# A change to a kernel

A Trainium2 kernel in raw Bass. Each change is traced through the code before it is run; then its result is given, and at the end why.

## The inputs

From the reference program:

~~~python
D_MODEL = 2048
BATCH = 1
SEQ = 256
DEPTH = 1
D_POOL = D_MODEL // 2
POOL_WINDOWS = (2, 4, 8, 16)
POOL_GROUPS = len(POOL_WINDOWS)
POOL_GW = D_POOL // POOL_GROUPS
D_HGRN = D_MODEL // 2
HGRN_HEAD_DIM = 128
HGRN_HEADS = D_HGRN // HGRN_HEAD_DIM
CHUNK = 64
D_IN = D_POOL + 4 * D_HGRN + 2 * D_MODEL
D_FF = ((8 * D_MODEL // 3 + 127) // 128) * 128
CONV_WIDTH = 3
PLE_DIM = 256
EPS = 1e-6
kernel_name = "hybrid_pool_hgrn2_gated_block"
_drawn_inputs = setup_inputs
def setup_inputs(seed: int = 0) -> dict:
    key = jax.random.key(seed)
    ks = jax.random.split(key, 24)
    f32 = jnp.float32
    def nrm(k, shape, scale):
        return jax.random.normal(k, shape, f32) * scale
    L = DEPTH
    return {
        "x": nrm(ks[0], (BATCH, SEQ, D_MODEL), 1.0),
        "p": nrm(ks[1], (DEPTH, BATCH, SEQ, PLE_DIM), 1.0),
        "ln_mix_w": 1.0 + nrm(ks[2], (L, D_MODEL), 0.02),
        "w_in": nrm(ks[3], (L, D_MODEL, D_IN), D_MODEL ** -0.5),
        "pool_mix_w": nrm(ks[4], (L, POOL_GROUPS, POOL_GW, POOL_GW), POOL_GW ** -0.5),
        "pool_scale": 1.0 + nrm(ks[5], (L, D_POOL), 0.02),
        "hgrn_lb_logits": nrm(ks[6], (DEPTH + 1, D_HGRN), 0.1),
        "hgrn_norm_w": 1.0 + nrm(ks[7], (L, D_HGRN), 0.02),
        "w_branch_a": nrm(ks[8], (L, D_POOL, D_MODEL), D_POOL ** -0.5),
        "w_branch_b": nrm(ks[9], (L, D_HGRN, D_MODEL), D_HGRN ** -0.5),
        "w_out": nrm(ks[10], (L, D_MODEL, D_MODEL), D_MODEL ** -0.5),
        "ln_ffn_w": 1.0 + nrm(ks[11], (L, D_MODEL), 0.02),
        "w_up": nrm(ks[12], (L, D_MODEL, 2 * D_FF), D_MODEL ** -0.5),
        "conv_w": nrm(ks[13], (L, CONV_WIDTH, 2 * D_FF), CONV_WIDTH ** -0.5),
        "conv_b": nrm(ks[14], (L, 2 * D_FF), 0.01),
        "w_down": nrm(ks[15], (L, D_FF, D_MODEL), D_FF ** -0.5),
        "ln_ple_w": 1.0 + nrm(ks[16], (L, D_MODEL), 0.02),
        "w_ple_gate": nrm(ks[17], (L, D_MODEL, D_MODEL), D_MODEL ** -0.5),
        "w_ple": nrm(ks[18], (L, PLE_DIM, D_MODEL), PLE_DIM ** -0.5),
        "ln_final_w": 1.0 + nrm(ks[19], (D_MODEL,), 0.02),
    }
def setup_inputs(seed=0):
    import zlib
    import numpy as np
    out = dict(_drawn_inputs(seed))
    spreads = {}
    factors = {'ln_mix_w': 3.473,
     'pool_scale': 59.1,
     'hgrn_norm_w': 78.232,
     'ln_ffn_w': 14.316,
     'conv_b': 27.988,
     'ln_ple_w': 200.0,
     'ln_final_w': 24.504,
     'w_ple_gate': 22.832,
     'p': 8.0,
     'w_ple': 8.0}
    for name, (base, spread) in spreads.items():
        noise = np.random.default_rng([zlib.crc32(name.encode()), seed]).standard_normal(out[name].shape)
        drawn = base * np.exp(spread * noise) if base else spread * noise
        out[name] = __import__('jax').numpy.asarray(drawn.astype(out[name].dtype))
    for name, factor in factors.items():
        out[name] = (out[name] * factor).astype(out[name].dtype)
    return out
~~~

## The kernel

This version passes the check below. Parts that the changes do not touch are left out, as marked.

~~~python
from contextlib import ExitStack
import concourse.bass as bass
import numpy as np
from concourse import mybir
ALU = mybir.AluOpType
ACT = mybir.ActivationFunctionType
AX_X = mybir.AxisListType.X
F32 = mybir.dt.float32
F32R = mybir.dt.float32r
I32 = mybir.dt.int32
P = 128
SEQ = 256
TB = SEQ // P
D = 2048
KD = D // P
# ... lines 16 to 23 left out
KF = D_FF // P
PLE = 256
EPS = 1e-6
NCOL = 512
NQ = D // NCOL
FW = NCOL // 2
# ... lines 30 to 32 left out
RING = 4
LEAD = RING - 1
UK = KD // 2
# ... lines 36 to 49 left out
COL_Q, COL_F, COL_I, COL_G = (D_POOL + j * D_HGRN for j in range(4))
COL_GA = D_POOL + 4 * D_HGRN
COL_GB = COL_GA + D
PROJ = [c + NCOL * g for g in range(2) for c in (COL_Q, COL_F, COL_I, COL_G)] + [0, NCOL]
# ... lines 54 to 71 left out
def chunk_end(c):
# ... lines 73 to 78 left out
    if c < C_DOWN:
        return up_slot(c - C_UP)
    if c < C_GATE:
        return down_slot(c - C_DOWN)
# ... lines 83 to 89 stand in the diff
    + [(level_slot(g, l) + 2, f"prod{g}.{l}") for g in range(2) for l in range(1, 9)]
    + [(PV[g], f"pv{g}") for g in range(2)]
    + [(OBT[g], f"obT{g}") for g in range(2)]
    + [(END[8 + g] + 1 + 2 * k, f"{('band', 'mix')[k]}{g}") for g in range(2) for k in range(2)]
# ... lines 94 to 99 left out
AUX = {name: a for a, (_, name) in enumerate(AUX_USES)}
AUX_AT = {}
for _slot, _name in AUX_USES:
    AUX_AT.setdefault(_slot, []).append(_name)
assert len(AUX) == len(AUX_USES)
VECS = [("ln_mix", KD), ("ln_ffn", KD), ("ln_ple", KD), ("pool_scale", 8), ("hgrn_norm", 8), ("lb", 16)]
VCOL = {}
_n = 0
for _name, _rows in VECS:
    VCOL[_name] = _n
# ... lines 110 to 112 left out
SPLIT_TB = 3
# ... lines 114 to 116 left out
def build(nc, x, p, ln_mix_w, w_in, pool_mix_w, pool_scale, hgrn_lb_logits, hgrn_norm_w, w_branch_a,
          w_branch_b, w_out, ln_ffn_w, w_up, conv_w, conv_b, w_down, ln_ple_w, w_ple_gate, w_ple,
          ln_final_w, ident_c, levels_c, band_c, out):
    with ExitStack() as ctx:
        def sem(name):
            return ctx.enter_context(nc.semaphore(name))
        def sb(name, shape, dt=F32, where=ctx):
            return where.enter_context(nc.sbuf_tensor(name, shape, dt))
        ident = sb("ident", [P, P])
# ... lines 126 to 135 left out
        junk = sb("junk", [P, NCOL])
        warm = sb("warm", [P, TB * 4])
        sb("fill", [P, FILL])
        x_tok = sb("x_tok", [P, TB, D])
        xT_hi = sb("xT_hi", [P, KD, SEQ], F32R)
        xT_lo = sb("xT_lo", [P, KD, SEQ], F32R)
        raw = sb("raw", [P, RING, 2, NCOL])
        w_hi = sb("w_hi", [P, RING, 2, NCOL], F32R)
        w_lo = sb("w_lo", [P, RING, 2, NCOL], F32R)
# ... lines 145 to 166 left out
        mrows = sb("mrows", [KD, P], F32, hg)
# ... lines 168 to 171 left out
        mT_hi = sb("mT_hi", [P, KD, SEQ], F32R, mg)
        mT_lo = sb("mT_lo", [P, KD, SEQ], F32R, mg)
# ... lines 174 to 177 left out
        aT_hi = sb("aT_hi", [P, KF, SEQ], F32R, ffn)
        aT_lo = sb("aT_lo", [P, KF, SEQ], F32R, ffn)
        up_tmp = ExitStack()
        z_tok = sb("z_tok", [P, TB, NCOL], F32, up_tmp)
        cv = sb("cv", [P, 4, SEQ], F32, up_tmp)
        act_sig = sb("act_sig", [P, 2, SEQ], F32, up_tmp)
        act = sb("act", [P, 2, SEQ], F32, up_tmp)
        up_tmp.close()
        p_tok = sb("p_tok", [P, TB, PLE], F32, ffn)
        pT_hi = sb("pT_hi", [P, 2, SEQ], F32R, ffn)
        pT_lo = sb("pT_lo", [P, 2, SEQ], F32R, ffn)
# ... lines 189 to 193 left out
        main = ctx.enter_context(nc.psum_tensor("main", [P, 2, TB, NCOL], F32))
        aux = ctx.enter_context(nc.psum_tensor("aux", [P, 2, 2 * NCOL], F32))
        raw_full = [sem(f"raw_full{r}") for r in range(RING)]
        hi_full = sem("hi_full")
# ... lines 198 to 204 stand in the diff
            sem, ("vec_ready", "cvec_ready", "lb_ready", "scan_keep_set", "half_set"))
        xT_hi_ready, xT_ready = map(sem, ("xT_hi_ready", "xT_ready"))
        tok_ready = sem("tok_ready")
        qT_ready, sig_f, gate_lin, gate_f, log_f, b_ready = map(
            sem, ("qT_ready", "sig_f", "gate_lin", "gate_f", "log_f", "b_ready"))
        arg_ready, dec_ready, qk_ready = map(sem, ("arg_ready", "dec_ready", "qk_ready"))
        arg_part = sem("arg_part")
        sc_zero, sc_ready, scX_ready = map(sem, ("sc_zero", "sc_ready", "scX_ready"))
        v_ready, g_sig, g_ready = map(sem, ("v_ready", "g_sig", "g_ready"))
        o_ready, o_sq, o_sum, o_ms, o_root, o_rstd, o_gated, o_normed = map(
            sem, ("o_ready", "o_sq", "o_sum", "o_ms", "o_root", "o_rstd", "o_gated", "o_normed"))
        obT_hi_ready, obT_ready = map(sem, ("obT_hi_ready", "obT_ready"))
        dT_ready, yaT_hi_ready, yaT_ready = map(sem, ("dT_ready", "yaT_hi_ready", "yaT_ready"))
        gates_ready, gated, m_ready, mT_hi_ready, mT_ready = map(
            sem, ("gates_ready", "gated", "m_ready", "mT_hi_ready", "mT_ready"))
        x_new, sq_ready, ms_sum, ms_ready, root_ready, rstd_ready = map(
            sem, ("x_new", "sq_ready", "ms_sum", "ms_ready", "root_ready", "rstd_ready"))
        z_ready, conv0, conv1, conv2, sig_u, prod_u, act_ready, aT_hi_ready, aT_ready = map(
            sem, ("z_ready", "conv0", "conv1", "conv2", "sig_u", "prod_u", "act_ready", "aT_hi_ready", "aT_ready"))
        pT_hi_ready, pT_ready, sig_ready, emb_ready, y_pre = map(
            sem, ("pT_hi_ready", "pT_ready", "sig_ready", "emb_ready", "y_pre"))
        gate_done, ple_done, end_sq, base_sum, base_ready, end_ms, end_root, end_rstd = map(
            sem, ("gate_done", "ple_done", "end_sq", "base_sum", "base_ready", "end_ms", "end_root", "end_rstd"))
        y_low, y_high = sem("y_low"), sem("y_high")
        newton = sem("newton")
        def row_tiles(w):
            return w[0].rearrange("(k p) n -> p k n", p=P)
        w_in_v, w_a_v, w_b_v, w_out_v = map(row_tiles, (w_in, w_branch_a, w_branch_b, w_out))
        w_up_v, w_down_v, w_pg_v, w_ple_v = map(row_tiles, (w_up, w_down, w_ple_gate, w_ple))
        def aux_flat(name):
            return aux[:, AUX[name] % 2, :]
        def aux_blocks(name, n=4):
            return aux[:, AUX[name] % 2, 0:n * SEQ].rearrange("p (b t) -> p b t", t=SEQ)
        def aux_arrived(eng, name, it=None):
            eng.wait_ge(aux_ready, plus(AUX[name] + 1, 2, it))
        def chunk_done(eng, c, it=None):
            eng.wait_ge(units_done, plus(chunk_end(c), 2 * UK, it))
        def main_acc(c, tb, width=NCOL):
            return main[:, c % 2, tb, 0:width]
        def width_of(u, it):
            return 2 * LAST_FW if it is None and DOWN - UK + LEAD <= u < DOWN else NCOL
        def cols(n):
            return slice(n * NCOL, (n + 1) * NCOL)
# ... lines 248 to 255 left out
        def _(sp):
            def slot_split(u, it=None):
                if u >= RING:
                    sp.wait_ge(lo_full, plus(u - RING + 1, 2 * UK, it))
            def rows(u, w, k, col):
                slot_split(u)
                n = min(2, w.shape[1] - k)
                sp.dma_start(raw[:, u % RING, 0:n, :], w[:, k:k + n, col:col + NCOL]).then_inc(raw_full[u % RING], 32)
            def up_unit(u, k, col, width, it=None):
                def src(c):
                    at = slice(c, c + width) if it is None else bass.ds(it * (2 * FW) + c, width)
                    return w_up_v[:, k:k + 2, at]
                slot_split(u, it)
# ... lines 269 to 281 stand in the diff
                    sp.dma_start(levels[:], levels_c).then_inc(late_in, 16)
                    sp.dma_start(band[:], band_c).then_inc(late_in, 16)
                    sp.dma_start(mixw[:].rearrange("p g a n -> p (g a) n"),
                                 pool_mix_w[0].rearrange("g (a p) n -> p (g a) n", p=P)).then_inc(late_in, 16)
            u = MIX
            for n in range(NQ):
                for w, k, col in ((w_in_v, UK, COL_GA), (w_in_v, UK, COL_GB), (w_a_v, UB, 0), (w_b_v, UB, 0)):
# ... lines 289 to 295 left out
            for i in range(UK):
                up_unit(UP + i, 2 * i, 0, FW)
            with sp.Fori(0, UP_PAIRS) as it:
                for j in (1, 2):
                    for i in range(UK):
                        up_unit(UP + j * UK + i, 2 * i, j * FW, FW, it)
            for i in range(UK):
                up_unit(DOWN - UK + i, 2 * i, (NUP - 1) * FW, LAST_FW)
            u = DOWN
            for n in range(NQ):
                for i in range(UD):
                    rows(u, w_down_v, 2 * i, n * NCOL)
                    u += 1
                    if n == 0 and i == 10:
                        sp.wait_ge(aT_ready, NUP)
                        sp.dma_start(p_tok[:], p[0, 0].rearrange("(b p) n -> p b n", p=P)).then_inc(p_in, 16)
            for n in range(NQ):
                for i in range(UK):
                    rows(u, w_pg_v, 2 * i, n * NCOL)
                    u += 1
                    if n == 0 and i == 5:
                        sp.wait_ge(units_done, GATE)
                        sp.dma_start(lnf[:], ln_final_w.rearrange("(a n) -> a n", a=1).to_broadcast([P, D])).then_inc(lnf_in, 16)
# ... lines 319 to 321 left out
            def send(tb, at):
                sp.dma_start(out_v[:, tb, at], x_tok[:, tb, at]).then_inc(out_done, 16)
            sp.wait_ge(y_high, 2)
            send(0, slice(2 * NCOL, D))
            sp.wait_ge(y_low, 1)
            send(0, slice(0, 2 * NCOL))
            sp.wait_ge(y_high, 3)
            send(1, cols(2))
            sp.wait_ge(y_low, 2)
            send(1, cols(0))
            sp.wait_ge(y_high, 4)
            send(1, cols(3))
            sp.wait_ge(y_low, 3)
            send(1, cols(1))
            sp.wait_ge(out_done, 16 * 6)
        @block.tensor
        def _(pe):
# ... lines 339 to 355 left out
            def aux_released(name):
                kind, g = name.rstrip("0123456789."), name.split(".")[0][-1:]
                g = int(g) if g.isdigit() else 0
                if kind == "vec":
                    pe.wait_ge(vec_ready, 1)
# ... lines 361 to 367 stand in the diff
                    pe.wait_ge(sig_f, 2 * (g + 1))
                elif kind == "diag":
                    pe.wait_ge(sc_ready, 8 * g + 1)
# ... lines 371 to 384 left out
                elif name[:3] == "x1T":
                    pe.wait_ge(xT_ready, 4 * (NQ + g + 1))
                elif name[:3] == "x2T":
                    pe.wait_ge(xT_ready, 4 * (2 * NQ + g + 1))
# ... lines 389 to 392 left out
            def aux_begin(name):
                if AUX[name] >= 2:
                    aux_released(AUX_USES[AUX[name] - 2][1])
            def row_tile(u, c, i, n, hi, lo, k, a, tb, width=NCOL, tiles=2):
                acc = main_acc(c, tb, width)
                th = hi[:, k + a, tb * P:(tb + 1) * P]
                tl = lo[:, k + a, tb * P:(tb + 1) * P]
                wh = w_hi[:, u % RING, a, 0:width]
                wl = w_lo[:, u % RING, a, 0:width]
                first, end = i == 0 and a == 0, i == n - 1 and a == tiles - 1
                pe.matmul(acc, th, wh, start=first, stop=False)
                pe.matmul(acc, th, wl, start=False, stop=False)
                return pe.matmul(acc, tl, wh, start=False, stop=end)
# ... lines 406 to 413 stand in the diff
                    main_released(c - 2)
                unit(u, c, i, n, hi, lo, k, **more)
                for name in AUX_AT.get(u, ()):
                    side(name)
            def transposes(name, src, n=4):
                dst = aux_blocks(name)
                for b in range(n):
                    for tb in range(TB):
# ... lines 422 to 428 stand in the diff
                pe.wait_ge(const_in, 16 * 2)
                pe.transpose(aux_flat("vec")[:, 0:KD], mrows[:], ident[0:KD, 0:KD]).then_inc(aux_ready, 1)
            def other_vectors():
                pe.wait_ge(vec_in, 16 * 9)
                flat = aux_flat("cvec")
                pe.transpose(flat[:, NCOL:NCOL + NVEC - KD], vrows[:], ident[0:NVEC - KD, 0:NVEC - KD])
                for j in range(4):
                    o = j * P
                    mm = pe.transpose(flat[:, o:o + 2 * KF], crows[:, j, :], ident[0:2 * KF, 0:2 * KF])
                mm.then_inc(aux_ready, 1)
            def score_diag(g):
# ... lines 440 to 442 left out
                for h in range(4):
                    for t in range(TB):
                        o, s = (2 * h + t) * P, slice(t * P, (t + 1) * P)
                        mm = pe.matmul(flat[:, o:o + P], kT[:, h, s], qT[:, h, s], start=True, stop=True)
                mm.then_inc(aux_ready, 1)
            def score_level(g, l):
                pe.wait_ge(qk_ready, 8 * g + l)
                flat, e = aux_flat(f"prod{g}.{l}"), dec[:, l % 2, :]
                for h in range(4):
                    for t in range(TB if l < 8 else 1):
                        a = h * SEQ + t * P
# ... lines 454 to 458 left out
                        mm = pe.matmul(flat[:, o:o + n], e[:, a:a + P], right, start=True, stop=True)
                mm.then_inc(aux_ready, 1)
            def read_out(g):
# ... lines 462 to 465 left out
                for h in range(4):
# ... lines 467 to 470 left out
                    mm = pe.matmul(o, scT[:, 2 * h + 1, :], v_tok[:, 1, hc], start=False, stop=True)
                mm.then_inc(aux_ready, 1)
            def pool_means(g):
                pe.wait_ge(tok_ready, 8 + 2 * (g + 1))
                pe.wait_ge(late_in, 16 * 3)
                dst = aux_blocks(f"band{g}")
                for b in range(4):
                    w, bc = 2 * g + b // 2, slice(b * P, (b + 1) * P)
                    pe.matmul(dst[:, b, :], tok[:, 0, bc], band[:, w, 0:2 * P], start=True, stop=False)
                    mm = pe.matmul(dst[:, b, P:2 * P], tok[:, 1, bc], band[:, w, 2 * P:3 * P], start=False, stop=True)
                mm.then_inc(aux_ready, 1)
            def pool_mix(g):
                pe.wait_ge(dT_ready, g + 1)
                dst = aux_blocks(f"mix{g}")
                for b in range(4):
                    w, o = 2 * g + b // 2, (b % 2) * P
                    for a in range(2):
                        mm = pe.matmul(dst[:, b, :], mixw[:, w, a, o:o + P], dT[:, 2 * (b // 2) + a, :],
                                       start=(a == 0), stop=(a == 1))
                mm.then_inc(aux_ready, 1)
            def side(name):
                aux_begin(name)
                if name == "vec":
                    vectors()
# ... lines 495 to 502 stand in the diff
                elif name[:2] == "fT":
                    pe.wait_ge(tok_ready, 4 * int(name[2]) + 4)
                    transposes(name, tok_block(tok))
                elif name[:4] == "diag":
                    score_diag(int(name[4]))
                elif name[:4] == "prod":
                    score_level(int(name[4]), int(name[6]))
                elif name[:2] == "pv":
                    read_out(int(name[2]))
                elif name[:3] == "obT":
                    pe.wait_ge(o_normed, int(name[3]) + 1)
                    transposes(name, tok_block(o_heads))
                elif name[:4] == "band":
                    pool_means(int(name[4]))
                elif name[:3] == "mix":
                    pool_mix(int(name[3]))
                elif name[:2] == "mT":
                    pe.wait_ge(m_ready, int(name[2]) + 1)
                    transposes(name, tok_block(m_tok))
                elif name[:3] == "x1T":
                    pe.wait_ge(x_new, 2 * (int(name[3]) + 1))
                    transposes(name, x_block(int(name[3])))
                elif name[:3] == "x2T":
                    pe.wait_ge(x_new, 2 * (NQ + int(name[3]) + 1))
                    transposes(name, x_block(int(name[3])))
                elif name[:2] == "zT":
                    pe.wait_ge(z_ready, 2 * (int(name[2:]) + 1))
                    transposes(name, tok_block(z_tok), n=4 if int(name[2:]) < NUP - 1 else 2)
# ... lines 531 to 544 stand in the diff
                for k, (hi, lo, nu) in enumerate(((xT_hi, xT_lo, UK), (xT_hi, xT_lo, UK),
                                                  (yaT_hi, yaT_lo, UB), (obT_hi, obT_lo, UB))):
                    for i in range(nu):
                        if n == 0 and i == 0 and k >= 2:
                            pe.wait_ge((yaT_ready, obT_ready)[k - 2], 8)
                        chunk_unit(u, C_MIX + 4 * n + k, i, nu, hi, lo, 2 * i)
# ... lines 551 to 557 left out
            for i in range(UK):
                if i % 2 == 0:
                    pe.wait_ge(xT_ready, 4 * (NQ + i // 2 + 1))
                chunk_unit(UP + i, C_UP, i, UK, xT_hi, xT_lo, 2 * i)
            with pe.Fori(0, UP_PAIRS) as it:
                for j in (1, 2):
                    for i in range(UK):
                        unit(UP + j * UK + i, C_UP + j, i, UK, xT_hi, xT_lo, 2 * i, it=it)
# ... lines 566 to 568 left out
            for i in range(UK):
                chunk_unit(DOWN - UK + i, C_DOWN - 1, i, UK, xT_hi, xT_lo, 2 * i, width=2 * (LAST_FW))
# ... lines 571 to 577 left out
            for n in range(NQ):
                c = C_GATE + 2 * n
                for i in range(UK if n < NQ - 1 else UK - SPLIT_TB):
                    if n == 0 and i % 2 == 0:
                        pe.wait_ge(xT_ready, 4 * (2 * NQ + i // 2 + 1))
# ... lines 583 to 590 left out
            for tb in range(TB):
                for j in range(SPLIT_TB):
                    pe.wait_ge(lo_full, u + j + 1)
                    for a in range(2):
                        i = UK - SPLIT_TB + j
                        mm = row_tile(u + j, c, i, UK, xT_hi, xT_lo, 2 * i, a, tb)
                mm.then_inc(gate_done, 1)
                if tb == 0:
                    main_released(c - 1)
                pe.wait_ge(lo_full, u + SPLIT_TB + 1)
                for a in range(2):
                    mm = row_tile(u + SPLIT_TB, c + 1, 0, 1, pT_hi, pT_lo, 0, a, tb)
                mm.then_inc(ple_done, 1)
        @block.scalar
        def _(ac):
            def split_hi(u, it=None):
                if u >= UNITS:
                    return
                ac.wait_ge(raw_full[u % RING], plus(32 * (u // RING + 1), 32 * (2 * UK // RING), it))
                if u >= RING:
                    ac.wait_ge(units_done, plus(u - RING + 1, 2 * UK, it))
                w = width_of(u, it)
                ac.activation(w_hi[:, u % RING, :, 0:w], raw[:, u % RING, :, 0:w], ACT.Copy).then_inc(hi_full, 1)
            def store(c, dst, norm, done, func=ACT.Copy):
                chunk_done(ac, c)
# ... lines 616 to 624 stand in the diff
                for tb in range(TB):
                    if norm or n or tb:
                        ac.wait_ge(sq_ready, TB * (NQ * norm + n) + tb)
                    ac.activation(junk[:], x_tok[:, tb, cols(n)], ACT.Square,
                                  accum_out=ssq[:, norm, tb, n:n + 1]).then_inc(sq_ready, 1)
# ... lines 630 to 644 left out
            def hgrn(g, s):
# ... lines 646 to 650 left out
                if s == END[c] + 2:
# ... lines 652 to 654 left out
                    ac.activation(qT[:], aux_blocks(f"qT{g}"), ACT.Copy).then_inc(qT_ready, 1)
# ... lines 656 to 658 left out
                if s == END[c + 1] + 2:
                    aux_arrived(ac, f"fT{g}")
                    ac.activation(kT[:], aux_blocks(f"fT{g}"), ACT.Sigmoid, scale=-1.0).then_inc(sig_f, 1)
                    ac.activation(bT[:], aux_blocks(f"fT{g}"), ACT.Sigmoid).then_inc(sig_f, 1)
# ... lines 663 to 676 left out
                if s == level_slot(g, 8) + 3:
                    aux_arrived(ac, f"prod{g}.8")
                    src = aux_flat(f"prod{g}.8")[:, 0:NCOL].rearrange("p (h t) -> p h t", h=4)
                    ac.activation(scX[:], src, ACT.Copy).then_inc(scX_ready, 1)
                if s == PV[g] + 1:
                    aux_arrived(ac, f"pv{g}")
                    ac.activation(dec[:, 0, :], aux_flat(f"pv{g}"), ACT.Copy).then_inc(o_ready, 1)
            def pool_branch(g, s):
# ... lines 685 to 687 left out
                if s == END[8 + g] + 2:
# ... lines 689 to 691 left out
                    ac.activation(dT[:], aux_blocks(f"band{g}"), ACT.Copy).then_inc(dT_ready, 1)
            def up_post(j, i, it=None):
                nf = 2 if j < NUP - 1 else 1
                f0 = lambda f: slice(f, f + 1) if it is None else bass.ds(it * 4 + f, 1)
                if i == 0:
                    chunk_done(ac, C_UP + j, it)
                    for tb in range(TB):
                        ac.activation(z_tok[:, tb, 0:2 * nf * P], main_acc(C_UP + j, tb, 2 * nf * P), ACT.Copy,
                                      scale=rstd[:, 1, tb:tb + 1]).then_inc(z_ready, 1)
                if i == 2:
                    name = f"zT{j:02d}"
                    aux_arrived(ac, name, it)
                    for b in range(2 * nf):
                        f = 2 * j + b % nf + KF * (b // nf)
                        last_op = ac.activation(cv[:, b, :], aux_blocks(name)[:, b, :], ACT.Identity,
# ... lines 707 to 709 left out
                    ac.wait_ge(conv2, plus(j + 1, 2, it))
                    ac.activation(act_sig[:, 0:nf, :], cv[:, 0:nf, :], ACT.Sigmoid).then_inc(sig_u, 1)
                if i == 6:
                    ac.wait_ge(act_ready, plus(j + 1, 2, it))
# ... lines 714 to 728 stand in the diff
                    if s == END[8 + g] + 4:
                        hi_blocks(f"mix{g}", yaT_hi, 4 * g, VCOL["pool_scale"] + 4 * g, yaT_hi_ready)
                    if s == OBT[g] + 1:
                        hi_blocks(f"obT{g}", obT_hi, 4 * g, VCOL["hgrn_norm"] + 4 * g, obT_hi_ready)
                for n in range(NQ):
# ... lines 734 to 739 left out
                    if s == merge_slot(n, 3) + 2:
                        aux_arrived(ac, f"mT{n}")
                        ac.activation(mT_hi[:, 4 * n:4 * n + 4, :], aux_blocks(f"mT{n}"), ACT.Copy).then_inc(mT_hi_ready, 1)
                    for norm, at, name, vec in ((1, out_slot(n), f"x1T{n}", "ln_ffn"), (2, down_slot(n), f"x2T{n}", "ln_ple")):
                        if s == at + 1:
                            ac.wait_ge(x_new, 2 * (NQ * (norm - 1) + n + 1))
                            squares(norm, n)
                        if s == at + 2:
                            hi_blocks(name, xT_hi, 4 * n, VCOL[vec] + 4 * n, xT_hi_ready)
# ... lines 749 to 752 left out
                    if s == ple_slot(n) + 1 and n < NQ - 1:
                        ac.wait_ge(x_new, 2 * (2 * NQ + n + 1))
                        squares(3, n)
                if UP + UK <= s < DOWN + UK:
                    up_post((s - UP) // UK - 1, s % UK)
# ... lines 758 to 768 stand in the diff
            ac.wait_ge(rstd_ready, 2)
            ac.wait_ge(cvec_ready, 2)
            with ac.Fori(0, UP_PAIRS) as it:
                for j in (1, 2):
                    for i in range(UK):
                        split_hi(UP + j * UK + i + LEAD, it)
# ... lines 775 to 777 left out
            def end_gate(tb):
# ... lines 779 to 781 left out
                ac.activation(sig_g[:, tb, :], main_acc(C_GATE + 2 * NQ - 2, tb), ACT.Sigmoid,
                              scale=rstd[:, 2, tb:tb + 1]).then_inc(sig_ready, 1)
            def end_square(tb, b, count):
                ac.wait_ge(x_new, 2 * (3 * NQ - 1) + count)
                ac.wait_ge(sq_ready, TB * (4 * NQ - 1))
                if count > 1:
                    ac.wait_ge(end_sq, count - 1)
                at = slice((NQ - 1) * NCOL, D) if b is None else slice((NQ - 1) * NCOL + b * FW, (NQ - 1) * NCOL + (b + 1) * FW)
                ac.activation(junk[:, 0:at.stop - at.start], x_tok[:, tb, at], ACT.Square,
                              accum_out=ssq_end[:, tb, b or 0:(b or 0) + 1]).then_inc(end_sq, 1)
            def end_scale(tb, at):
                ac.activation(x_tok[:, tb, at], x_tok[:, tb, at], ACT.Copy, scale=rstd[:, 3, tb:tb + 1]).then_inc(y_low, 1)
# ... lines 794 to 797 left out
            end_scale(0, slice(0, 2 * NCOL))
# ... lines 799 to 802 left out
            end_scale(1, cols(0))
            end_scale(1, cols(1))
        @block.vector
        def _(dve):
            def split_lo(u, it=None):
                if u >= UNITS:
                    return
                dve.wait_ge(hi_full, plus(u + 1, 2 * UK, it))
# ... lines 811 to 819 stand in the diff
            steps = [0]
            def step(ins):
                steps[0] += 1
                ins.then_inc(newton, 1)
                dve.wait_ge(newton, steps[0])
            def rsqrt(ms, first, tmp, dst, done):
                step(dve.tensor_tensor(tmp, first, first, ALU.mult))
                step(dve.scalar_tensor_tensor(out=tmp, in0=tmp, scalar=-0.5, in1=ms, op0=ALU.mult, op1=ALU.mult))
                dve.scalar_tensor_tensor(out=dst, in0=tmp, scalar=1.5, in1=first, op0=ALU.add, op1=ALU.mult).then_inc(done, 1)
# ... lines 829 to 836 left out
            def exponents(g, l):
# ... lines 838 to 841 left out
                if l == 1:
                    ev, bv = halves(e, CHUNK), halves(bT_flat, CHUNK)
                    end = bv[:, :, 0, CHUNK - 1:CHUNK].to_broadcast([P, 8, CHUNK])
                    dve.tensor_tensor(ev[:, :, 0, :], end, bv[:, :, 0, :], ALU.subtract).then_inc(arg_ready, 1)
                elif l < 8:
# ... lines 847 to 850 left out
                    dve.tensor_tensor(ev[:, :, 1, :], bv[:, :, 1, :], ref, ALU.subtract).then_inc(arg_ready, 1)
# ... lines 852 to 924 left out
            def up_post(j, i, it=None):
                nf = 2 if j < NUP - 1 else 1
                f0 = lambda f: slice(f, f + 1) if it is None else bass.ds(it * 4 + f, 1)
                if i == 2:
                    dve.wait_ge(conv0, plus(j + 1, 2, it))
                    z = aux_blocks(f"zT{j:02d}")
                    for tap, done in ((1, conv1), (0, conv2)):
                        d = 2 - tap
                        for b in range(2 * nf):
                            f = 2 * j + b % nf + KF * (b // nf)
                            last_op = dve.scalar_tensor_tensor(
                                out=cv[:, b, d:SEQ], in0=z[:, b, 0:SEQ - d], scalar=convT[:, tap, f0(f)],
                                in1=cv[:, b, d:SEQ], op0=ALU.mult, op1=ALU.add)
                        last_op.then_inc(done, 1)
# ... lines 939 to 943 left out
                    dve.tensor_tensor(act[:, 0:nf, :], act[:, 0:nf, :], act_sig[:, 0:nf, :], ALU.mult).then_inc(act_ready, 1)
                if i == 6:
                    dve.wait_ge(aT_hi_ready, plus(j + 1, 2, it))
# ... lines 947 to 956 stand in the diff
                    dve.tensor_copy(vecT[:, KD:NVEC], aux_flat("cvec")[:, NCOL:NCOL + NVEC - KD]).then_inc(cvec_ready, 1)
                if s == 7:
                    dve.wait_ge(cvec_ready, 2)
                    lbc = VCOL["lb"]
                    dve.tensor_tensor(lbT[:, 1, :], vecT[:, lbc:lbc + 8], vecT[:, lbc + 8:lbc + 16], ALU.subtract).then_inc(lb_ready, 1)
# ... lines 962 to 968 left out
                for g in range(2):
                    hgrn(g, s)
                    if s == END[8 + g] + 4:
                        lo_blocks(f"mix{g}", yaT_lo, yaT_hi, 4 * g, VCOL["pool_scale"] + 4 * g, yaT_hi_ready, yaT_ready, 4 * g)
                    if s == OBT[g] + 1:
                        lo_blocks(f"obT{g}", obT_lo, obT_hi, 4 * g, VCOL["hgrn_norm"] + 4 * g, obT_hi_ready, obT_ready, 4 * g)
                for n in range(NQ):
                    for k, sig in ((2, sig_a), (3, sig_b)):
                        if s == merge_slot(n, k):
                            chunk_done(dve, C_MIX + 4 * n + k)
                            dve.wait_ge(gates_ready, 4 * n + 4)
                            for tb in range(TB):
                                dve.tensor_tensor(sig[:, tb, :], main_acc(C_MIX + 4 * n + k, tb), sig[:, tb, :], ALU.mult).then_inc(gated, 1)
# ... lines 982 to 986 left out
                    if s == merge_slot(n, 3) + 2:
                        dve.wait_ge(mT_hi_ready, n + 1)
                        dve.tensor_tensor(mT_lo[:, 4 * n:4 * n + 4, :], aux_blocks(f"mT{n}"),
                                          mT_hi[:, 4 * n:4 * n + 4, :].bitcast(F32), ALU.subtract).then_inc(mT_ready, 1)
                    for norm, c, at, name, vec in ((1, C_WOUT + n, out_slot(n), f"x1T{n}", "ln_ffn"),
                                                   (2, C_DOWN + n, down_slot(n), f"x2T{n}", "ln_ple")):
                        if s == at:
# ... lines 994 to 996 left out
                            for tb in range(TB):
                                dve.tensor_tensor(x_tok[:, tb, cols(n)], main_acc(c, tb), x_tok[:, tb, cols(n)], ALU.add).then_inc(x_new, 1)
                        if s == at + 1 and n == NQ - 1:
                            mean_square(norm)
                            inverse_rms(norm)
                        if s == at + 2:
                            lo_blocks(name, xT_lo, xT_hi, 4 * n, VCOL[vec] + 4 * n, xT_hi_ready, xT_ready, 4 * (NQ * norm + n))
                    if s == ple_slot(n) and n < NQ - 1:
                        chunk_done(dve, C_GATE + 2 * n + 1)
                        for tb in range(TB):
                            dve.wait_ge(sig_ready, 2 * n + tb + 1)
                            dve.tensor_tensor(sig_g[:, tb, :], main_acc(C_GATE + 2 * n + 1, tb), sig_g[:, tb, :], ALU.mult).then_inc(emb_ready, 1)
                        for tb in range(TB):
                            dve.wait_ge(emb_ready, 2 * n + tb + 1)
                            dve.tensor_tensor(x_tok[:, tb, cols(n)], x_tok[:, tb, cols(n)], sig_g[:, tb, :], ALU.add).then_inc(x_new, 1)
                    if s == ple_slot(n) + 2 and n < NQ - 1:
                        dve.wait_ge(lnf_in, 16)
                        for tb in range(TB):
                            dve.wait_ge(sq_ready, TB * (3 * NQ + n) + tb + 1)
                            dve.tensor_tensor(x_tok[:, tb, cols(n)], x_tok[:, tb, cols(n)], lnf[:, cols(n)], ALU.mult).then_inc(y_pre, 1)
# ... lines 1017 to 1020 left out
                        dve.tensor_scalar(base[:, 1, :], base[:, 0, :], 1.0 / D, EPS, ALU.mult, ALU.add).then_inc(base_ready, 1)
                if UP + UK <= s < DOWN + UK:
                    up_post((s - UP) // UK - 1, s % UK)
# ... lines 1024 to 1034 stand in the diff
            with dve.Fori(0, UP_PAIRS) as it:
                for j in (1, 2):
                    for i in range(UK):
                        split_lo(UP + j * UK + i + LEAD, it)
# ... lines 1039 to 1041 left out
            def end_embed(tb, at, count):
                sig = sig_g[:, tb, at]
                dve.tensor_tensor(sig, main[:, (C_GATE + 1) % 2, tb, at], sig, ALU.mult).then_inc(emb_ready, 1)
                dve.wait_ge(emb_ready, 2 * (NQ - 1) + count)
                xs = x_tok[:, tb, (NQ - 1) * NCOL + at.start:(NQ - 1) * NCOL + at.stop]
                dve.tensor_tensor(xs, xs, sig, ALU.add).then_inc(x_new, 1)
            def end_mean(tb, b, src, dst, count, done):
                dve.wait_ge(end_sq, count)
                dve.scalar_tensor_tensor(out=dst, in0=ssq_end[:, tb, b:b + 1], scalar=1.0 / D, in1=src,
                                         op0=ALU.mult, op1=ALU.add).then_inc(done, 1)
            def end_rsqrt(tb):
                t = slice(tb, tb + 1)
# ... lines 1054 to 1056 left out
            def end_scale(tb):
                xs = x_tok[:, tb, cols(NQ - 2)]
# ... lines 1059 to 1080 left out
        def _(pool):
            def power(base, dst, done):
                pool.tensor_tensor(dst, base, minus_half[:, 0:base.shape[1]], ALU.pow).then_inc(done, 1)
# ... lines 1084 to 1087 left out
            for src, name, n in ((ln_ffn_w, "ln_ffn", KD), (ln_ple_w, "ln_ple", KD),
                                 (pool_scale, "pool_scale", 8), (hgrn_norm_w, "hgrn_norm", 8)):
                r = VCOL[name] - KD
                pool.dma_start(vrows[r:r + n, :], src[0].rearrange("(r c) -> r c", c=P)).then_inc(vec_in, 16)
# ... lines 1092 to 1101 left out
            for g in range(2):
                if g:
                    pool.wait_ge(aux_ready, AUX["pv0"] + 1)
# ... lines 1105 to 1132 left out
    S, T = np.arange(SEQ)[:, None], np.arange(SEQ)[None, :]
# ... lines 1134 to 1137 left out
    return (np.eye(P, dtype=np.float32), np.stack(masks, 1).astype(np.float32),
            np.stack(bands, 1).astype(np.float32))
# ... lines 1140 to 1153 left out
~~~

## The check

Each version is built for the chip and then run in the instruction-level simulator with its race detector on. The run must end, and the outputs must be finite and agree with the reference within bounds. A version can fail by a data race, a semaphore race, a deadlock, NaN or inf, wrong values, a read of memory that it has not written, or a refusal by the build. The simulator fills memory that was never written with NaN and refuses most reads of bytes that still belong to an earlier tile. The race detector takes semaphore waits and drains, with what follows from them, as order. Queue order serves between TensorE's matmuls and transposes, except in the row-tile case below; on another engine it does not order a compute instruction's write after an earlier compute instruction's read, whatever the distance. It also counts as data races, when nothing orders them, two engines on one PSUM bank and 32-partition quadrant, reads included; two matmuls from different row tiles of one tiling mode into one bank and quadrant; and two Pool instructions in which different Q7 cores both read or both write the same 16 partitions, the cores being counted from each operand's start partition. A wait on an engine's compute instruction covers its earlier compute instructions. Most reads of SBUF or PSUM bytes last written under another tensor's name are refused, padding included.

## Change 1, to the kernel above

~~~diff
--- before.py
+++ after.py
@@ -83,7 +83,7 @@
     return (gate_slot, ple_slot)[(c - C_GATE) % 2]((c - C_GATE) // 2)
 P_T = DOWN + 14
 AUX_USES = sorted(
-    [(-2, "vec"), (-1, "xT0"), (0, "xT1"), (2, "xT2"), (4, "xT3"), (6, "cvec")]
+    [(-3, "vec"), (-2, "xT0"), (-1, "xT1")] + [(i - 2.5, f"xT{i}") for i in range(2, UK)] + [(6, "cvec")]
     + [(END[4 * g] + 1, f"qT{g}") for g in range(2)]
     + [(END[4 * g + 1] + 1, f"fT{g}") for g in range(2)]
     + [(LEVEL0[g] + 1, f"diag{g}") for g in range(2)]
@@ -198,7 +198,8 @@
         lo_full = sem("lo_full")
         units_done = sem("units_done")
         aux_ready = sem("aux_ready")
-        x_in = [sem(f"x_in{n}") for n in range(NQ)]
+        x_in = [sem(f"x_in{i}") for i in range(UK)]
+        junk_set, first_raw, first_hi, first_lo = map(sem, ("junk_set", "first_raw", "first_hi", "first_lo"))
         const_in, vec_in, late_in, p_in, lnf_in, out_done = map(
             sem, ("const_in", "vec_in", "late_in", "p_in", "lnf_in", "out_done"))
         vec_ready, cvec_ready, lb_ready, scan_keep_set, half_set = map(
@@ -269,13 +270,18 @@
                 sp.dma_start(raw[:, u % RING, :, 0:width], src(col)).then_inc(raw_full[u % RING], 16)
                 sp.dma_start(raw[:, u % RING, :, width:2 * width], src(D_FF + col)).then_inc(raw_full[u % RING], 16)
             x_v = x[0].rearrange("(b p) n -> p b n", p=P)
-            sp.dma_start(mrows[:], ln_mix_w[0].rearrange("(r c) -> r c", c=P)).then_inc(const_in, 16)
-            sp.dma_start(ident[:], ident_c).then_inc(const_in, 16)
-            sp.dma_start(x_tok[:, :, cols(0)], x_v[:, :, cols(0)]).then_inc(x_in[0], 16)
-            for u in range(4):
+            def x_piece(i):
+                at = slice(i * FW, (i + 1) * FW)
+                sp.dma_start(x_tok[:, :, at], x_v[:, :, at]).then_inc(x_in[i], 16)
+            x_piece(0)
+            at = slice(PROJ[0], PROJ[0] + NCOL)
+            sp.dma_start(raw[:, 0, 0, :], w_in_v[:, 0, at]).then_inc(first_raw, 16)
+            sp.dma_start(raw[:, 0, 1, :], w_in_v[:, 1, at]).then_inc(raw_full[0], 32)
+            for u in range(1, 4):
+                x_piece(u)
                 rows(u, w_in_v, 2 * u, PROJ[0])
-                if u < NQ - 1:
-                    sp.dma_start(x_tok[:, :, cols(u + 1)], x_v[:, :, cols(u + 1)]).then_inc(x_in[u + 1], 16)
+            for i in range(4, UK):
+                x_piece(i)
             for u in range(4, MIX):
                 rows(u, w_in_v, 2 * (u % UK), PROJ[u // UK])
                 if u == 14:
@@ -361,7 +367,7 @@
                 elif kind == "cvec":
                     pe.wait_ge(cvec_ready, 2)
                 elif kind == "xT":
-                    pe.wait_ge(xT_ready, 4 * (g + 1))
+                    pe.wait_ge(xT_ready, 2 * (g + 1))
                 elif kind == "qT":
                     pe.wait_ge(qT_ready, g + 1)
                 elif kind == "fT":
@@ -406,8 +412,33 @@
             def unit(u, c, i, n, hi, lo, k, it=None, width=NCOL, tiles=2):
                 pe.wait_ge(lo_full, plus(u + 1, 2 * UK, it))
                 for a in range(tiles):
+                    if a and u < UK:
+                        for name in AUX_AT.get(u - 0.5, ()):
+                            side(name)
                     for tb in range(TB):
                         mm = row_tile(u, c, i, n, hi, lo, k, a, tb, width, tiles)
+                mm.then_inc(units_done, 1)
+            def first_row_tile():
+                wh, wl = w_hi[:, 0, 0, :], w_lo[:, 0, 0, :]
+                th, tl = ([t[:, 0, tb * P:(tb + 1) * P] for tb in range(TB)] for t in (xT_hi, xT_lo))
+                pe.wait_ge(xT_hi_ready, 1)
+                pe.wait_ge(first_hi, 1)
+                for tb in range(TB):
+                    pe.matmul(main_acc(0, tb), th[tb], wh, start=True, stop=False)
+                pe.wait_ge(first_lo, 1)
+                for tb in range(TB):
+                    pe.matmul(main_acc(0, tb), th[tb], wl, start=False, stop=False)
+                pe.wait_ge(xT_ready, 1)
+                for tb in range(TB):
+                    pe.matmul(main_acc(0, tb), tl[tb], wh, start=False, stop=False)
+            def first_unit():
+                first_row_tile()
+                for name in AUX_AT[-0.5]:
+                    side(name)
+                pe.wait_ge(xT_ready, 2)
+                pe.wait_ge(lo_full, 1)
+                for tb in range(TB):
+                    mm = row_tile(0, 0, 0, UK, xT_hi, xT_lo, 0, 1, tb)
                 mm.then_inc(units_done, 1)
             def chunk_unit(u, c, i, n, hi, lo, k, **more):
                 if i == 0 and c >= 2:
@@ -422,7 +453,8 @@
                         mm = pe.transpose(dst[:, b, tb * P:(tb + 1) * P], src(b, tb), ident[:])
                 mm.then_inc(aux_ready, 1)
             def x_block(n):
-                return lambda b, tb: x_tok[:, tb, n * NCOL + b * P:n * NCOL + (b + 1) * P]
+                o = int(n * NCOL)
+                return lambda b, tb: x_tok[:, tb, o + b * P:o + (b + 1) * P]
             def tok_block(t):
                 return lambda b, tb: t[:, tb, b * P:(b + 1) * P]
             def vectors():
@@ -495,8 +527,9 @@
                 elif name == "cvec":
                     other_vectors()
                 elif name[:2] == "xT":
-                    pe.wait_ge(x_in[int(name[2])], 16)
-                    transposes(name, x_block(int(name[2])))
+                    i = int(name[2])
+                    pe.wait_ge(x_in[i], 16)
+                    transposes(name, x_block(i / 2), n=2)
                 elif name[:2] == "qT":
                     pe.wait_ge(tok_ready, 4 * int(name[2]) + 2)
                     transposes(name, tok_block(tok))
@@ -531,14 +564,23 @@
                 else:
                     pe.wait_ge(p_in, 16)
                     transposes(name, tok_block(p_tok), n=2)
-            for s in (-2, -1):
-                for name in AUX_AT[s]:
-                    side(name)
+            def warm_up(n):
+                for _ in range(n):
+                    pe.matmul(main[:, 0, 0, 0:P], junk[:, 0:P], junk[:, 0:P], start=True, stop=True)
+            pe.wait_ge(junk_set, 1)
+            warm_up(5)
+            side("vec")
+            warm_up(3)
+            side("xT0")
+            warm_up(2)
+            side("xT1")
             u = 0
+            first_unit()
+            u = 1
             for c in range(C_MIX):
-                for i in range(UK):
-                    if c == 0 and i % 2 == 0:
-                        pe.wait_ge(xT_ready, 4 * (i // 2 + 1))
+                for i in range(c == 0, UK):
+                    if c == 0:
+                        pe.wait_ge(xT_ready, 2 * (i + 1))
                     chunk_unit(u, c, i, UK, xT_hi, xT_lo, 2 * i)
                     u += 1
             for n in range(NQ):
@@ -616,9 +658,9 @@
                 ac.wait_ge(rstd_ready, norm + 1)
                 for tb in range(TB):
                     ac.activation(dst(tb), main_acc(c, tb), func, scale=rstd[:, norm, tb:tb + 1]).then_inc(done, 1)
-            def hi_blocks(name, dst, first, vec, done):
+            def hi_blocks(name, dst, first, vec, done, n=4):
                 aux_arrived(ac, name)
-                for b in range(4):
+                for b in range(n):
                     ac.activation(dst[:, first + b, :], aux_blocks(name)[:, b, :], ACT.Copy,
                                   scale=vecT[:, vec + b:vec + b + 1]).then_inc(done, 1)
             def squares(norm, n):
@@ -714,15 +756,16 @@
                     k = slice(2 * j, 2 * j + nf) if it is None else bass.ds(it * 4 + 2 * j, nf)
                     ac.activation(aT_hi[:, k, :], act[:, 0:nf, :], ACT.Copy).then_inc(aT_hi_ready, 1)
             def slot(s):
+                if s == 0:
+                    x_hi(LEAD)
                 split_hi(s + LEAD)
-                if s in (0, 2, 4):
-                    n = s // 2 + 1
-                    hi_blocks(f"xT{n}", xT_hi, 4 * n, VCOL["ln_mix"] + 4 * n, xT_hi_ready)
+                if 0 < s < UK - LEAD:
+                    x_hi(s + LEAD)
                 if s == 9:
                     ac.wait_ge(lb_ready, 1)
                     ac.activation(lbT[:, 0, :], lbT[:, 1, :], ACT.Sigmoid).then_inc(lb_ready, 1)
-                if 3 <= s < 3 + NQ:
-                    squares(0, s - 3)
+                if 4 <= s < 4 + NQ:
+                    squares(0, s - 4)
                 for g in range(2):
                     hgrn(g, s)
                     pool_branch(g, s)
@@ -758,11 +801,18 @@
                 if s == P_T + 1:
                     aux_arrived(ac, "pT")
                     ac.activation(pT_hi[:], aux_blocks("pT", 2), ACT.Copy).then_inc(pT_hi_ready, 1)
+            ac.dma_start(ident[:], ident_c).then_inc(const_in, 16)
+            ac.dma_start(mrows[:], ln_mix_w[0].rearrange("(r c) -> r c", c=P)).then_inc(const_in, 16)
             ac.wait_ge(half_set, 1)
             ac.activation(warm[:], minus_half[:], ACT.Sigmoid)
             ac.wait_ge(vec_ready, 1)
-            hi_blocks("xT0", xT_hi, 0, VCOL["ln_mix"], xT_hi_ready)
-            for u in range(LEAD):
+            def x_hi(i):
+                hi_blocks(f"xT{i}", xT_hi, 2 * i, VCOL["ln_mix"] + 2 * i, xT_hi_ready, n=2)
+            x_hi(0)
+            ac.wait_ge(raw_full[0], 32)
+            ac.activation(w_hi[:, 0, 1, :], raw[:, 0, 1, :], ACT.Copy).then_inc(hi_full, 1)
+            for u in range(1, LEAD):
+                x_hi(u)
                 split_hi(u)
             for s in range(UP + UK):
                 slot(s)
@@ -811,9 +861,9 @@
                 w = width_of(u, it)
                 dve.tensor_tensor(w_lo[:, u % RING, :, 0:w], raw[:, u % RING, :, 0:w], w_hi[:, u % RING, :, 0:w].bitcast(F32),
                                   ALU.subtract).then_inc(lo_full, 1)
-            def lo_blocks(name, lo, hi, first, vec, hi_done, done, count):
-                for b in range(4):
-                    dve.wait_ge(hi_done, count + 2 * (b // 2) + 2)
+            def lo_blocks(name, lo, hi, first, vec, hi_done, done, count, n=4):
+                for b in range(n):
+                    dve.wait_ge(hi_done, count + b + 1)
                     dve.scalar_tensor_tensor(out=lo[:, first + b, :], in0=aux_blocks(name)[:, b, :],
                                              scalar=vecT[:, vec + b:vec + b + 1], in1=hi[:, first + b, :].bitcast(F32),
                                              op0=ALU.mult, op1=ALU.subtract).then_inc(done, 1)
@@ -947,10 +997,11 @@
                     k = slice(2 * j, 2 * j + nf) if it is None else bass.ds(it * 4 + 2 * j, nf)
                     dve.tensor_tensor(aT_lo[:, k, :], act[:, 0:nf, :], aT_hi[:, k, :].bitcast(F32), ALU.subtract).then_inc(aT_ready, 1)
             def slot(s):
+                if s == 0:
+                    x_lo(LEAD)
                 split_lo(s + LEAD)
-                if s in (0, 2, 4):
-                    n = s // 2 + 1
-                    lo_blocks(f"xT{n}", xT_lo, xT_hi, 4 * n, VCOL["ln_mix"] + 4 * n, xT_hi_ready, xT_ready, 4 * n)
+                if 0 < s < UK - LEAD:
+                    x_lo(s + LEAD)
                 if s == 6:
                     aux_arrived(dve, "cvec")
                     dve.tensor_copy(convT[:], aux_flat("cvec")[:, 0:4 * P].rearrange("p (j f) -> p j f", j=4)[:, :, 0:2 * KF]).then_inc(cvec_ready, 1)
@@ -1024,11 +1075,21 @@
                 if s == P_T + 1:
                     dve.wait_ge(pT_hi_ready, 1)
                     dve.tensor_tensor(pT_lo[:], aux_blocks("pT", 2), pT_hi[:].bitcast(F32), ALU.subtract).then_inc(pT_ready, 1)
+            dve.memset(junk[:, 0:P], 1.0).then_inc(junk_set, 1)
             aux_arrived(dve, "vec")
             dve.tensor_copy(vecT[:, 0:KD], aux_flat("vec")[:, 0:KD]).then_inc(vec_ready, 1)
             dve.wait_ge(vec_ready, 1)
-            lo_blocks("xT0", xT_lo, xT_hi, 0, VCOL["ln_mix"], xT_hi_ready, xT_ready, 0)
-            for u in range(LEAD):
+            def x_lo(i):
+                lo_blocks(f"xT{i}", xT_lo, xT_hi, 2 * i, VCOL["ln_mix"] + 2 * i, xT_hi_ready, xT_ready, 2 * i, n=2)
+            dve.wait_ge(first_raw, 16)
+            dve.tensor_copy(w_hi[:, 0, 0, :], raw[:, 0, 0, :]).then_inc(first_hi, 1)
+            dve.wait_ge(first_hi, 1)
+            dve.tensor_tensor(w_lo[:, 0, 0, :], raw[:, 0, 0, :], w_hi[:, 0, 0, :].bitcast(F32), ALU.subtract).then_inc(first_lo, 1)
+            x_lo(0)
+            dve.wait_ge(hi_full, 1)
+            dve.tensor_tensor(w_lo[:, 0, 1, :], raw[:, 0, 1, :], w_hi[:, 0, 1, :].bitcast(F32), ALU.subtract).then_inc(lo_full, 1)
+            for u in range(1, LEAD):
+                x_lo(u)
                 split_lo(u)
             for s in range(UP + UK):
                 slot(s)
~~~

### Trace

1. The diff, hunk by hunk.
- `AUX_USES`: four `xT` uses of `aux` become eight (`xT0`..`xT7`), some at half slots.
- Semaphores: `x_in` grows to UK = 8; adds `junk_set`, `first_raw`, `first_hi`, `first_lo`.
- SP: x arrives in 256-column pieces; unit 0's `raw[:, 0]` comes as two DMAs; `ident` and `mrows` leave this queue.
- PE `aux_released`: the `xT` threshold is 2 per piece.
- PE `unit`: transposes between the two row tiles of units below UK; new `first_row_tile` and `first_unit`.
- PE `x_block`, `side`: a half-index offset, n=2 blocks.
- PE start: warm-up matmuls on `junk` into `main[:, 0, 0, 0:P]`; chunk 0 starts at i = 1.
- ACT: `hi_blocks` takes n; `slot` uses `x_hi` and shifts `squares` by one; `ident` and `mrows` are loaded from ACT; unit 0's half 1 is split here.
- DVE: `lo_blocks` takes n and waits `count + b + 1` in place of `count + 2 * (b // 2) + 2`; `slot` uses `x_lo`; memset of `junk`; unit 0's half 0 is split here.

2. `AUX_USES` numbering. `vec` is 0, `xT0`..`xT7` are 1..8, `cvec` is 9; formerly `cvec` was 5. Four uses are added, an even number, so the parity of later uses is kept. The slot keys are -0.5, 0.5, ..., 4.5 for `xT2`..`xT7`. `first_unit` takes -0.5, and `unit` looks up `u - 0.5`, so u = 1 takes `xT3` and u = 5 takes `xT7`. Every use is issued once, in index order.

3. Reuse of `aux`. `xT1` (2) waits for `vec_ready` 1. `xT2` (3) waits for the release of `xT0`, `xT_ready` >= 2. `xT7` (8) waits for `xT5`, 12. `cvec` (9) waits for `xT6`, 14. Each piece adds two to `xT_ready`, so the thresholds fit.

4. Can the halves deadlock? PE at unit 1 needs `xT_ready` 4 and `lo_full` 2. ACT and DVE run piece 1 and split 1 before any slot, and `xT1` is issued before `first_unit`. At slot 0, `x_hi(3)` needs `xT3`, which PE issues inside unit 1 after split 1. At slot 4, `split_hi(7)` needs `units_done` 4 and `x_hi(7)` needs `xT7`, issued in unit 5 after split 5, done at slot 2. `xT7` also needs `xT_ready` 12, from `x_lo(5)` at slot 2. No cycle appears.

5. Unit 0's raw slot. The second DMA adds 32 to `raw_full[0]`, so ACT's 32 and later 64 still mean units 0 and 4. DVE waits `first_raw` 16 for half 0, and `hi_full` 1 before half 1's subtraction. SP refills raw slot 0 after `lo_full` 1, which follows DVE's reads and, through `hi_full`, ACT's read. DVE's write of `w_hi[:, 0, 0, :]` reaches PE by `first_hi`; ACT overwrites it after `units_done` 1. DVE's dependent read of it waits `first_hi`. This closes.

6. PE's first row tile. It waits `xT_hi_ready` 1, `first_hi`, `first_lo`, then `xT_ready` 1, so every operand is written. The row tile with a = 1 waits `xT_ready` 2 and `lo_full` 1; in `row_tile`, `i == 0 and a == 0` is false there, so it accumulates. The two `tb` use separate banks, and `first_row_tile` starts each with one `start=True`. The warm-up's 128 columns in bank 0 are overwritten by that start's matmul. Values are kept.

7. `junk`. The memset writes columns 0 to 127 before `junk_set` 1. ACT's first `squares` overwrites it at slot 4, after waits on `xT1`..`xT7`, whose `aux_ready` increments follow the warm-ups on PE. Ordered.

8. x pieces and constants. `x_block(i / 2)` gives `int(i / 2 * 512)`, that is 256·i: 0, 256, ..., 1792. PE waits `x_in[i]` 16 first. `squares(0, 3)` at slot 7 follows `x_hi(7)`, so all columns have landed. `const_in` still reaches 32 from two DMAs, on ACT's queue now, and plain HWDGE copies from there are legal.

9. `lo_blocks`. Does waiting for only one block leave ACT and DVE on one PSUM bank? A block is SEQ = 256 fp32 columns, 1 KiB; the Trainium skill's PSUM page gives a bank as 2 KiB, 512 fp32. `aux` is `[P, 2, 2 * NCOL]` fp32, so each of its two halves covers two banks, and blocks 0 and 1 of `aux_blocks(name)` share one bank over all 128 partitions.

10. Trace for piece 0. ACT runs `hi_blocks("xT0", ..., n=2)`: after `aux_arrived` it reads block 0 and adds one to `xT_hi_ready`, then reads block 1 with no wait between, adding the second. DVE runs `lo_blocks(..., 0, n=2)`: for b = 0 it waits `xT_hi_ready` >= 1 and reads `aux_blocks(name)[:, 0, :]`. The value 1 says ACT is done with block 0; it says nothing of block 1. So ACT's read of block 1 and DVE's read of block 0 are on the same bank and quadrants.

11. Does something else order that pair? Before `x_lo(0)` DVE waits `aux_ready` 1 (PE's `vec`), `first_raw` (SP's DMA), `first_hi` (its own) and `vec_ready`; none follows ACT's block 1. DVE's wait on `hi_full` 1, which would come after ACT's block 1, stands after `x_lo(0)`. In the other direction ACT waits on nothing from DVE between its two activations. The pair is unordered. The removed threshold, `count + 2 * (b // 2) + 2`, gave 2 for both b = 0 and b = 1, so both ACT reads of the bank were done first.

12. The same page says ScalarE reading with VectorE reading one bank × quadrant raises `PSUM_COLLISION`, even at disjoint columns. The check counts reads too. The same holds for pieces 1 to 7 (wait 2i + 1), and for the n=4 users `mix`, `obT`, `x1T` and `x2T`, where b = 0 and b = 2 meet ACT's b = 1 and b = 3.

13. Weighing. Deadlock, unwritten reads and wrong sums closed in steps 2 to 8. The fault is the per-block wait in `lo_blocks`, met first on `xT0` near the start. ACT issues block 1 right after block 0 while DVE is released by block 0's increment, so overlap is the likely schedule and lack of order is certain. The forecast is a data race by PSUM bank conflict between ACT and DVE.

Verdict before the run: it fails with a data race (chance of passing: 4 in 100).

### Result

The version failed with a data race.

~~~text
PsumBankConflict: PSUM bank conflict (core 0): DVE READ(aux) and the earlier Activation READ(aux) both use PSUM bank 6, partitions 0-31, and nothing orders them: the earlier instruction is Activation instruction #5 and engine DVE is only synchronized with Activation instructions through #4.
Prior Instruction I-6404 : ACT Activation out=[dt.float32r@xT_hi_set+256:[[4096, 128], [1, 256]]] in=[dt.float32@aux_set+1280:[[2048, 128], [1, 256]], 0, dt.float32@vecT_set+1:[[80, 128], [1, 1]], 0] func=ActivationFunctionType.Copy  update:S[xT_hi_ready]++1
Current Instruction I-8074 : DVE TensorScalarPtr wait:S[xT_hi_ready]>=1 out=[dt.float32r@xT_lo_set:[[4096, 128], [1, 256]]] in=[dt.float32@aux_set+1024:[[2048, 128], [1, 256]], dt.float32@vecT_set:[[80, 128], [1, 1]], dt.float32@xT_hi_set:[[4096, 128], [1, 256]]] op0=AluOpType.mult reverse0=False op1=AluOpType.subtract reverse1=False apply_transpose=False is_tensor_scalar_addr=False is_scalar_tensor_tensor=True is_tensor_tensor_scan=False negate_second_output=False  update:S[xT_ready]++1
~~~

## Trying a fix

Step 10 found it. Activation instruction #5 reads aux_set+1280, block 1 of xT0, and DVE's wait for xT_hi_ready>=1 covers only #4 while it reads +1024 in bank 6. The wait must again count both blocks of a bank, for n=2 and n=4 callers alike, so the threshold in lo_blocks is restored.

~~~diff
--- before.py
+++ after.py
@@ -864,5 +864,5 @@
             def lo_blocks(name, lo, hi, first, vec, hi_done, done, count, n=4):
                 for b in range(n):
-                    dve.wait_ge(hi_done, count + b + 1)
+                    dve.wait_ge(hi_done, count + 2 * (b // 2) + 2)
                     dve.scalar_tensor_tensor(out=lo[:, first + b, :], in0=aux_blocks(name)[:, b, :],
                                              scalar=vecT[:, vec + b:vec + b + 1], in1=hi[:, first + b, :].bitcast(F32),
~~~

With n=2 the threshold is 2i + 2 for both blocks, and with n=4 it is 2 and then 4 above count, so each DVE read follows both ACT reads of its bank. ACT adds those increments without waiting for DVE between them, so no new deadlock appears. The remaining risk is a second fault hidden behind this early stop, in the warm-up matmuls, the split of unit 0 or the piece order, which the trace found closed. Chance of passing: 82 in 100.

The patched version passed the check.

The pass confirms the cause and the repair, which cures the fault: one restored threshold orders each DVE read after both ACT reads of its bank, for n=2 and n=4 callers. It gives up DVE's start on block 0 while ACT is still on block 1. A piece fills only one of the two banks in its half of `aux`, so giving each block its own bank could keep that. The patched version was not run on a chip.

## Why change 1 failed

The deciding rule is one engine per PSUM bank and quadrant at a time, reads included; the check and the Trainium skill's PSUM page agree on it. Before the change, `count + 2 * (b // 2) + 2` protected these lines, since it released DVE only when ACT had left the bank.

A chip would be harmed when the reads overlap, which back-to-back issue makes likely (not run): that page measured ScalarE and VectorE reads colliding, with an error and mostly wrong data.

The trace in hindsight. Steps 9 to 11 decided it: the two blocks share one bank, the first wait does not cover ACT's second read, and no other wait orders the pair.

Step 12 extended the fault to pieces 1 to 7 and to the n = 4 users. The message names only the first pair, so the rest was not shown by a run of its own; the restored line covers them all. The patched version's pass also settles, for the simulator, the deadlock, first-unit and `junk` doubts closed in steps 4 to 7.

To carry over. When a wait between two engines' accesses to PSUM, reads included, is narrowed to cover fewer blocks, work out the block's size against the 2 KiB bank: the finer semaphore value is safe only if each access of the other engine that it no longer covers lies in another bank or quadrant, or is ordered by something else.
